# A change to a kernel

A Trainium2 kernel in raw Bass. Each change is traced through the code before it is run; then its result is given, and at the end why.

## The inputs

From the reference program:

~~~python
D_MODEL = 1024
BATCH = 1
SEQ = 512
DEPTH = 1
DEC_BATCH = 8
DEC_SEQ = 16
PAST_LEN = 256
CHUNK = 64
D_A = 512
A_GROUPS = 4
A_GROUP_DIM = D_A // A_GROUPS
GMLP_CHUNK = 128
D_B = 512
B_HEADS = 8
B_HEAD_DIM = D_B // B_HEADS
CONV_WIDTH = 4
LRU_C = 8.0
D_IN = 2 * D_A + 2 * D_B
D_MIX = D_A + D_B
PEER_HEADS = 8
N_KEYS = 128
N_EXPERTS = N_KEYS * N_KEYS
D_KEY = 256
D_HALF = D_KEY // 2
PEER_TOPK = 16
PEER_BLOCK = 128
EPS = 1e-6
kernel_name = "hybrid_gmlp_rglru_peer_stream_step"
_drawn_inputs = setup_inputs
def setup_inputs(seed: int = 0) -> dict:
    key = jax.random.key(seed)
    ks = jax.random.split(key, 32)
    f32 = jnp.float32
    nrm = lambda k, shape, s: jax.random.normal(k, shape, f32) * s
    gain = lambda k, shape: 1.0 + 0.01 * jax.random.normal(k, shape, f32)
    a0 = jax.random.uniform(ks[13], (DEPTH, D_B), f32, 0.9, 0.999) ** (1.0 / LRU_C)
    lam = jnp.log(a0) - jnp.log1p(-a0)
    return {
        "x_prompt": jax.random.normal(ks[0], (BATCH, SEQ, D_MODEL), f32),
        "x_sample": jax.random.normal(ks[1], (DEC_BATCH, DEC_SEQ, D_MODEL), f32),
        "state_conv": jax.random.normal(ks[2], (DEPTH, DEC_BATCH, CONV_WIDTH - 1, D_B), f32),
        "state_lru": 0.5 * jax.random.normal(ks[3], (DEPTH, DEC_BATCH, D_B), f32),
        "g_mix": gain(ks[4], (DEPTH, D_MODEL)),
        "w_in": nrm(ks[5], (DEPTH, D_MODEL, D_IN), D_MODEL ** -0.5),
        "g_v": gain(ks[6], (DEPTH, D_A)),
        "w_s": nrm(ks[7], (DEPTH, A_GROUPS, GMLP_CHUNK, GMLP_CHUNK), GMLP_CHUNK ** -0.5),
        "b_s": 1.0 + 0.1 * jax.random.normal(ks[8], (DEPTH, A_GROUPS, GMLP_CHUNK), f32),
        "conv_w": nrm(ks[9], (DEPTH, CONV_WIDTH, D_B), CONV_WIDTH ** -0.5),
        "conv_b": nrm(ks[10], (DEPTH, D_B), 0.02),
        "w_a": nrm(ks[11], (DEPTH, B_HEADS, B_HEAD_DIM, B_HEAD_DIM), B_HEAD_DIM ** -0.5),
        "b_a": nrm(ks[12], (DEPTH, D_B), 0.02),
        "w_i": nrm(ks[14], (DEPTH, B_HEADS, B_HEAD_DIM, B_HEAD_DIM), B_HEAD_DIM ** -0.5),
        "b_i": nrm(ks[15], (DEPTH, D_B), 0.02),
        "lam": lam,
        "g_out_a": gain(ks[16], (DEPTH, D_A)),
        "g_out_b": gain(ks[17], (DEPTH, D_B)),
        "w_out": nrm(ks[18], (DEPTH, D_MIX, D_MODEL), D_MIX ** -0.5),
        "g_ffn": gain(ks[19], (DEPTH, D_MODEL)),
        "w_q": nrm(ks[20], (DEPTH, D_MODEL, PEER_HEADS * D_KEY), D_MODEL ** -0.5),
        "k_sub1": nrm(ks[21], (DEPTH, N_KEYS, D_HALF), D_HALF ** -0.5),
        "k_sub2": nrm(ks[22], (DEPTH, N_KEYS, D_HALF), D_HALF ** -0.5),
        "u_tab": nrm(ks[23], (DEPTH, N_EXPERTS, D_MODEL), D_MODEL ** -0.5),
        "v_tab": nrm(ks[24], (DEPTH, N_EXPERTS, D_MODEL), PEER_HEADS ** -0.5),
        "g_final": gain(ks[25], (D_MODEL,)),
    }
def setup_inputs(seed=0):
    import zlib
    import numpy as np
    out = dict(_drawn_inputs(seed))
    spreads = {}
    factors = {'g_mix': 10.779,
     'g_v': 30.24,
     'b_a': 7.835,
     'b_i': 6.561,
     'g_out_a': 30.649,
     'g_out_b': 31.888,
     'g_ffn': 25.224,
     'g_final': 174.883,
     'conv_b': 3.157}
    for name, (base, spread) in spreads.items():
        noise = np.random.default_rng([zlib.crc32(name.encode()), seed]).standard_normal(out[name].shape)
        drawn = base * np.exp(spread * noise) if base else spread * noise
        out[name] = __import__('jax').numpy.asarray(drawn.astype(out[name].dtype))
    for name, factor in factors.items():
        out[name] = (out[name] * factor).astype(out[name].dtype)
    return out
~~~

## The kernel

This version passes the check below. Parts that the changes do not touch are left out, as marked.

~~~python
from contextlib import ExitStack
import concourse.bass as bass
from concourse import mybir
F32 = mybir.dt.float32
I32 = mybir.dt.int32
U32 = mybir.dt.uint32
ALU = mybir.AluOpType
ACT = mybir.ActivationFunctionType
AX_X = mybir.AxisListType.X
P = 128
D = 1024
DC = D // P
DH = 512
HC = DH // P
GROUPS = 4
TILES = 5
NB, NT = 8, 16
TAPS = 4
HIST = TAPS - 1
SEGS = NT + HIST
HEADS = 8
TOPK = 16
SLOTS = HEADS * TOPK
RING = 8
PAIRS = SLOTS // 2
CHOOSE_AT = [41 + 5 * (h // 2) + 2 * (h % 2) for h in range(HEADS - 1)] + [PAIRS - 1]
DIAGS = 4
PW = 256
PIECES = 12
NORMS = 9
EPS = 1e-6
LOWEST = -3.0e38
LRU_C = 8.0
COLS = {}
_at = 0
for _name, _n in (("g_mix", DC), ("g_a", HC), ("g_b", HC), ("conv_w", HC * TAPS), ("conv_b", HC), ("b_a", HC),
                  ("b_i", HC), ("lam", HC), ("bs_prompt", GROUPS), ("bs_sample", GROUPS)):
    COLS[_name] = (_at, _at + _n)
    _at += _n
NCOLS = _at
class When:
    def __init__(self, offset, reg=None):
        self.offset, self.reg = offset, reg
    def __call__(self, per, k):
        fixed = self.offset * per + k
        return fixed if self.reg is None else self.reg * per + fixed
class Steps:
    def __init__(self, eng, own, held):
        self.eng, self.own, self.held = eng, own, held
        self.per, self.count, self.last = 0, 0, None
    def after(self):
        if self.last is not None:
            self.eng.wait_ge(*self.last)
    def after_held(self):
        self.after()
        self.eng.sem_inc(self.held, 1)
    def step(self, ins, n):
        self.count += 1
        ins.then_inc(self.own, 1)
        self.last = (self.own, n(self.per, self.count))
    def gives(self, ins, sem, value):
        ins.then_inc(sem, 1)
        self.last = (sem, value)
def hybrid_layer(nc, x_all, cols, conv_state, lru_state, w_in, w_out, w_q, ws_t, w_a, w_i, keys_t, rows, experts,
                 y_all, v_rows, state_sample, state_prompt):
    with ExitStack() as ctx:
        def sb(name, shape, dt=F32):
            return ctx.enter_context(nc.sbuf_tensor(name, [P] + shape, dt))
        def sem(name):
            return ctx.enter_context(nc.semaphore(name))
# ... lines 71 to 74 left out
        h2n = sb("h2n", [D])
        x1 = sb("x1", [D])
        h2 = sb("h2", [D])
# ... lines 78 to 83 left out
        xbuf = sb("xbuf", [HC, NB * SEGS])
        xc = sb("xc", [HC, P])
        hl = ug[:].rearrange("p (m t) -> p m t", m=HC)
        g_ffn = sb("g_ffn", [D])
        g_fin = sb("g_fin", [D])
        g_v = sb("g_v", [DH])
# ... lines 90 to 92 left out
        keys = sb("keys", [2, P])
        ident = sb("ident", [P])
        ones = sb("ones", [2])
        iota_i = sb("iota_i", [TOPK], I32)
        iota = sb("iota", [TOPK])
# ... lines 98 to 101 left out
        carry = sb("carry", [HC, NB])
        cin = sb("cin", [HC, NB])
        last = sb("last", [HC, NB * (HIST + 1)])
# ... lines 105 to 131 left out
        ws_s = ring[:, 0, 0:GROUPS * P].rearrange("p (g n) -> p g n", g=GROUPS)
        accY = ctx.enter_context(nc.psum_tensor("accY", [P, 2, 512], F32))
        ps = [ctx.enter_context(nc.psum_tensor(f"psF{i}", [P, 512], F32)) for i in range(4)]
        pt = ctx.enter_context(nc.psum_tensor("psT", [P, 2, 512], F32))
        par_in = sem("par_in")
        rows_in = sem("rows_in")
        wq_in = sem("wq_in")
        ws_in = sem("ws_in")
        wsp_in = sem("wsp_in")
        wab_in = sem("wab_in")
        st_in = sem("st_in")
# ... lines 143 to 145 left out
        pool_set = sem("pool_set")
        dve_set = sem("dve_set")
        act_set = sem("act_set")
        dve_step = sem("dve_step")
# ... lines 150 to 170 left out
        yb_done = sem("yb_done")
        ybsq_done = sem("ybsq_done")
        ybT_done = sem("ybT_done")
        ssqb_done = sem("ssqb_done")
        x1_done = sem("x1_done")
        h2_done = sem("h2_done")
        q_done = sem("q_done")
        qT_done = sem("qT_done")
        sc_done = sem("sc_done")
        best_done = sem("best_done")
        soft_done = sem("soft_done")
        idx_ready = sem("idx_ready")
        xn_free = sem("xn_free")
        gat = [sem(f"gathered{r}") for r in range(RING)]
        dots = sem("dots")
        egelu = sem("egelu")
        diags = sem("diags")
        vdone = sem("vdone")
        y_taken = sem("y_taken")
        y_sq = sem("y_sq")
        y_ready = sem("y_ready")
        y_out = sem("y_out")
        v_out = sem("v_out")
        st_ready = sem("st_ready")
        st_out = sem("st_out")
        block = ctx.enter_context(nc.Block())
        def col(name, j=0, n=1):
            a = COLS[name][0] + j
            return par[:, a:a + n]
        def many(name, width):
            a, b = COLS[name]
            return par[:, a:b].unsqueeze(2).to_broadcast([P, b - a, width])
        uses = [len(range(r, SLOTS, RING)) for r in range(RING)]
        w_in_v = w_in.rearrange("(c p) n -> p c n", p=P)
# ... lines 205 to 209 left out
        def _(sp):
            def load_front(n):
                if n.offset or n.reg is not None:
                    sp.wait_ge(xn_free, n(1, 0))
                sp.dma_start(xn[:], x_all[bass.ds(n(P, 0), P), :]).then_inc(x_in, 16)
            def load_piece(n, k):
                if k >= 2 or n.offset or n.reg is not None:
                    sp.wait_ge(piece_done, n(PIECES, k - 1))
                sp.dma_start(wbuf[:, k % 2], pieces[k]).then_inc(w_in_s[k % 2], 16)
            def store_y(m):
                sp.wait_ge(y_ready, m(1, 1))
                sp.dma_start(y_all[bass.ds(m(P, 0), P), :], x1[:]).then_inc(y_out, 16)
            first = When(0)
            load_front(first)
            sp.dma_start(par[:], cols).then_inc(par_in, 16)
            load_piece(first, 0)
            load_piece(first, 1)
            for k in range(2, 8):
                load_piece(first, k)
            sp.wait_ge(v_done, 1)
            sp.dma_start(v_rows, vg[:]).then_inc(v_out, 16)
            for k in range(8, PIECES):
                load_piece(first, k)
            sp.dma_start(wq[:], w_q.rearrange("(c p) n -> p c n", p=P)).then_inc(wq_in, 16)
            sp.wait_ge(st_ready, 1)
            sp.dma_start(state_sample, last[:].rearrange("p m s -> p (m s)")).then_inc(st_out, 16)
            with sp.Fori(0, TILES - 1) as i:
                n, m = When(1, i), When(0, i)
                load_front(n)
                for k in range(PIECES):
                    load_piece(n, k)
                store_y(m)
            sp.wait_ge(st_ready, TILES)
            sp.dma_start(state_prompt, last[:].rearrange("p m s -> p (m s)")).then_inc(st_out, 16)
            store_y(When(TILES - 1))
            sp.wait_ge(v_out, 16)
            sp.wait_ge(st_out, 32)
            sp.wait_ge(y_out, 16 * TILES)
        @block.gpsimd
        def _(pool):
            nc.gpsimd.memset(eps[:], EPS).then_inc(eps_set, 1)
            nc.gpsimd.memset(ws_s, 0.0).then_inc(pool_set, 1)
            nc.gpsimd.memset(wab[:], 0.0).then_inc(pool_set, 1)
            nc.gpsimd.memset(wib[:], 0.0).then_inc(pool_set, 1)
            pool.wait_ge(pool_set, 3)
            for b in range(NB):
                pool.dma_start(ws_s[b * NT:(b + 1) * NT, :, b * NT:(b + 1) * NT],
                               ws_t[0:NT, :, 0:NT]).then_inc(ws_in, 16)
            for w, sbw in ((w_a, wab), (w_i, wib)):
                for e in range(2):
                    pool.dma_start(sbw[64 * e:64 * e + 64, :, 64 * e:64 * e + 64],
                                   w.rearrange("(m e) i j -> e i m j", e=2)[e]).then_inc(wab_in, 16)
            pool.dma_start(g_v[:], rows[0:1, 2 * D:2 * D + DH].to_broadcast([P, DH])).then_inc(rows_in, 16)
            pool.dma_start(ws[:], ws_t).then_inc(wsp_in, 16)
            pool.dma_start(xbuf[:].rearrange("p m (b s) -> p m b s", b=NB)[:, :, :, 0:HIST],
                           conv_state).then_inc(st_in, 16)
            pool.dma_start(carry[:], lru_state).then_inc(st_in, 16)
            pool.dma_start(g_ffn[:], rows[0:1, 0:D].to_broadcast([P, D])).then_inc(rows_in, 16)
            pool.dma_start(g_fin[:], rows[0:1, D:2 * D].to_broadcast([P, D])).then_inc(rows_in, 16)
            pool.dma_start(keys[:], keys_t).then_inc(rows_in, 16)
            nc.gpsimd.memset(ones[:], 1.0).then_inc(pool_set, 1)
            nc.gpsimd.iota(iota_i[:], [[1, TOPK]], 0, 0).then_inc(pool_set, 1)
            nc.gpsimd.memset(ident[:], 0.0).then_inc(pool_set, 1)
            pool.wait_ge(pool_set, 6)
            nc.gpsimd.affine_select(out=ident[:], in_=ident[:], compare_op=ALU.not_equal, fill=1.0, base=0,
                                    pattern=[[-1, P]], channel_multiplier=1).then_inc(pool_set, 1)
            pool.wait_ge(ws_in, 16 * NB)
            nc.gpsimd.affine_select(out=ws_s, in_=ws_s, compare_op=ALU.is_ge, fill=0.0, base=0,
                                    pattern=[[0, GROUPS], [1, P]], channel_multiplier=-1).then_inc(pool_set, 1)
            pool.wait_ge(wsp_in, 16)
            nc.gpsimd.affine_select(out=ws[:], in_=ws[:], compare_op=ALU.is_ge, fill=0.0, base=0,
                                    pattern=[[0, GROUPS], [1, P]], channel_multiplier=-1).then_inc(pool_set, 1)
            def gather_tile(m):
                for s in range(SLOTS):
                    if s % TOPK == 0:
                        pool.wait_ge(idx_ready, m(HEADS, s // TOPK + 1))
                        pool.sem_inc(pool_held, 1)
                    before = s - RING if s >= RING else s + (SLOTS - 1 - s) // RING * RING - SLOTS
                    pool.wait_ge(vdone, m(SLOTS, SLOTS + before + 1))
                    pool.sem_inc(pool_held, 1)
                    nc.gpsimd.indirect_dma_start(ring[:, s % RING], None, experts,
                                                 bass.IndirectOffsetOnAxis(ap=idc[:, s:s + 1], axis=0)
                                                 ).then_inc(gat[s % RING], 16)
            with pool.Fori(0, TILES) as i:
                gather_tile(When(0, i))
        @block.vector
        def _(v):
            st = Steps(v, dve_step, dve_held)
            V = nc.vector
# ... lines 299 to 317 left out
                v.wait_ge(dve_set, done)
                V.scalar_tensor_tensor(out=lt[:, 4], in0=lt[:, 4], scalar=1.0 / k, in1=lt[:, 3], op0=ALU.add,
                                       op1=ALU.mult).then_inc(dve_set, 1)
                done += 1
            v.wait_ge(dve_set, done)
            V.scalar_tensor_tensor(out=lt[:, 4], in0=lt[:, 4], scalar=1.0, in1=lt[:, 5], op0=ALU.add,
                                   op1=ALU.mult).then_inc(dve_set, 1)
            V.tensor_scalar(lt[:, 0], col("lam", 0, HC), 0.0, LRU_C, ALU.min, ALU.mult).then_inc(dve_set, 1)
            done += 2
            v.wait_ge(dve_set, done)
            V.scalar_tensor_tensor(out=lamc[:], in0=lt[:, 4], scalar=-2.0 * LRU_C, in1=lt[:, 0], op0=ALU.mult,
                                   op1=ALU.add).then_inc(dve_set, 1)
            v.wait_ge(pool_set, 7)
            V.tensor_copy(iota[:], iota_i[:]).then_inc(dve_set, 1)
            v.wait_ge(dve_set, done + 2)
            def rstd(n, j):
                st.step(V.reciprocal(rs[:, j:j + 1], rms[:, j:j + 1]), n)
            def front(p, n, sample):
                xs = xbuf[:].rearrange("p m (b s) -> p m b s", b=NB)
                def tap(m, k):
                    return xs[:, m, :, k:k + NT] if sample else xbuf[:, m, k:k + P]
                def seg(t):
                    return t.rearrange("p m (b s) -> p m b s", b=NB if sample else 1)
                if p == 1:
                    v.wait_ge(squares, n(NORMS, 2))
                    rstd(n, 0)
                    st.after()
                    st.gives(V.tensor_scalar(tmpA[:], xn[:], rs[:, 0:1], None, ALU.mult), h_done, n(1, 1))
                if p in (3, 35):
                    second = p == 35
                    v.wait_ge(turned, n(3, 3 if second else 1))
                    for b in range(2):
                        out = hT[:, 4 * b:4 * b + 4, :]
                        src = pt[:, b].rearrange("p (c t) -> p c t", c=4)
                        if second:
                            ins = V.tensor_copy(out, src)
                        else:
                            g = par[:, 4 * b:4 * b + 4].unsqueeze(2).to_broadcast([P, 4, P])
                            ins = V.tensor_tensor(out, src, g, ALU.mult)
                        if b == 0:
                            st.step(ins, n)
                        else:
                            st.gives(ins, hT_done, n(2, 2 if second else 1))
                if p == 7:
                    v.wait_ge(squares, n(NORMS, 4))
                    rstd(n, 1)
                    if sample:
                        v.wait_ge(rows_in, 64)
                    st.after()
                    st.gives(V.scalar_tensor_tensor(out=vg[:], in0=vg[:], scalar=rs[:, 1:2], in1=g_v[:], op0=ALU.mult,
# ... lines 368 to 387 left out
                if p == 13:
                    v.wait_ge(piece_done, n(PIECES, 6))
                    if sample:
                        v.wait_ge(st_in, 32)
                    for m in range(HC):
                        src = ps[2][:, m * P:(m + 1) * P]
# ... lines 394 to 518 left out
            def choose(h, n):
# ... lines 520 to 535 left out
                st.after()
                st.gives(V.tensor_scalar(nmax[:, h % 2:h % 2 + 1], top[:, 0:1], -1.0, None, ALU.mult), best_done,
                         n(HEADS, h + 1))
                st.step(V.tensor_scalar(selu[:, 0], sel[:], 4, None, ALU.logical_shift_right), n)
                st.step(V.tensor_scalar(selu[:, 1], sel[:], TOPK - 1, None, ALU.bitwise_and), n)
                st.after()
                st.step(V.tensor_copy(selfl[:], selu[:]), n)
                for half in range(2):
                    st.after()
                    st.step(V.tensor_tensor(eqm, selfl[:, half].unsqueeze(2).to_broadcast([P, TOPK, TOPK]),
                                            iota[:].unsqueeze(1).to_broadcast([P, TOPK, TOPK]), ALU.is_equal), n)
                    st.after()
                    st.step(V.tensor_tensor(eqm, eqm, idxf[:, half].unsqueeze(1).to_broadcast([P, TOPK, TOPK]),
                                            ALU.mult), n)
                    st.after()
                    st.step(V.tensor_reduce(e12[:, half], eqm, AX_X, ALU.add), n)
                st.after()
                st.gives(V.scalar_tensor_tensor(out=idc[:, h * TOPK:(h + 1) * TOPK], in0=e12[:, 0], scalar=float(P),
                                                in1=e12[:, 1], op0=ALU.mult, op1=ALU.add), idx_ready, n(HEADS, h + 1))
            def weights(h, n):
                v.wait_ge(soft_done, n(HEADS, h + 1))
                if n.offset or n.reg is not None:
                    v.wait_ge(diags, n(SLOTS, (h + 1) * TOPK))
                st.step(V.reciprocal(gsum[:, 2 + h % 2:3 + h % 2], gsum[:, h % 2:h % 2 + 1]), n)
                st.after()
                st.step(V.tensor_scalar(gc[:, h * TOPK:(h + 1) * TOPK], gexp[:, h % 2],
                                        gsum[:, 2 + h % 2:3 + h % 2], None, ALU.mult), n)
            def dot_pair(g, m):
                for s in (2 * g, 2 * g + 1):
                    v.wait_ge(gat[s % RING], m(16 * uses[s % RING], 16 * (s // RING + 1)))
                    if s % 2 == 0:
                        v.wait_ge(egelu, m(PAIRS, PAIRS + g - 3))
                    V.tensor_tensor_reduce(out=ring[:, s % RING, 0:D], in0=ring[:, s % RING, 0:D], in1=h2[:],
                                           scale=1.0, scalar=0.0, op0=ALU.mult, op1=ALU.add,
                                           accum_out=zt[:, s % 8:s % 8 + 1]).then_inc(dots, 1)
            def diag_pair(g, m):
                v.wait_ge(egelu, m(PAIRS, PAIRS + g + 1))
                for s in (2 * g, 2 * g + 1):
                    v.wait_ge(vdone, m(SLOTS, SLOTS + s - DIAGS + 1))
                    V.tensor_scalar(diag[:, s % DIAGS], ident[:], ge[:, s % 8:s % 8 + 1], gc[:, s:s + 1], ALU.mult,
                                    ALU.mult).then_inc(diags, 1)
            def adopt_h2(m):
                st.after()
                st.step(V.tensor_copy(h2[:], h2n[:]), m)
            def adopt_x(m):
                st.after()
                st.gives(V.tensor_copy(x1[:], xn[:]), xn_free, m(1, 1))
            def finish(m):
                v.wait_ge(vdone, m(SLOTS, 2 * SLOTS))
                V.tensor_tensor(x1[:], x1[:], accY[:].rearrange("p a b -> p (a b)"), ALU.add).then_inc(y_taken, 1)
                v.wait_ge(y_sq, m(2, 2))
                V.reciprocal(yrms[:, 2:3], yrms[:, 1:2]).then_inc(y_taken, 1)
                v.wait_ge(y_taken, m(2, 4))
                V.scalar_tensor_tensor(out=x1[:], in0=x1[:], scalar=yrms[:, 2:3], in1=g_fin[:], op0=ALU.mult,
                                       op1=ALU.mult).then_inc(y_ready, 1)
            first = When(0)
            for p in range(PAIRS):
                front(p, first, True)
            st.per = st.count + 0
            adopt_h2(first)
            weights(HEADS - 1, first)
            adopt_x(first)
            per = st.count
            st.per = per
            with v.Fori(0, TILES - 1) as i:
                n, m = When(1, i), When(0, i)
                st.count = 0
                for g in range(PAIRS):
                    dot_pair(g, m)
                    if g == 0:
                        st.last = (xn_free, n(1, 0))
                    diag_pair(g, m)
                    front(g, n, False)
                adopt_h2(n)
                weights(HEADS - 1, n)
                finish(m)
                v.wait_ge(y_out, m(16, 16))
                adopt_x(n)
                assert st.count == per, (st.count, per)
            m = When(TILES - 1)
            for g in range(PAIRS):
                dot_pair(g, m)
                diag_pair(g, m)
            finish(m)
        @block.scalar
        def _(a):
            st = Steps(a, act_step, act_held)
            A = nc.scalar
            a.sem_inc(egelu, PAIRS)
            a.wait_ge(eps_set, 1)
            a.wait_ge(dve_set, 3)
            A.activation(lt[:, 2], lt[:, 1], ACT.Exp).then_inc(act_set, 1)
            def mean_root(n, k, junk, src, j, width):
                A.activation(junk, src, ACT.Square, accum_out=ssq[:, j:j + 1]).then_inc(squares, 1)
                a.wait_ge(squares, n(NORMS, k))
                A.activation(rms[:, j:j + 1], ssq[:, j:j + 1], ACT.Sqrt, bias=eps[:, 0:1],
                             scale=1.0 / width).then_inc(squares, 1)
            def front(p, n):
                if p == 0:
                    a.wait_ge(x_in, n(16, 16))
                    mean_root(n, 1, tmpA[:], xn[:], 0, D)
                if p == 6:
                    a.wait_ge(piece_done, n(PIECES, 2))
                    A.activation(vg[:], ps[0][:], ACT.Gelu_apprx_tanh).then_inc(gelus, 1)
                    a.wait_ge(gelus, n(3, 1))
                    mean_root(n, 3, tmpB[:, 0:DH], vg[:], 1, DH)
                if p == 8:
                    a.wait_ge(piece_done, n(PIECES, 4))
                    A.activation(ug[:], ps[1][:], ACT.Gelu_apprx_tanh).then_inc(gelus, 1)
                if p == 11:
                    a.wait_ge(ya_done, n(1, 1))
                    mean_root(n, 5, tmpB[:, DH:D], ug[:], 2, DH)
                if p == 14:
                    a.wait_ge(piece_done, n(PIECES, 8))
                    A.activation(gg[:].rearrange("p m t -> p (m t)"), ps[3][:], ACT.Gelu_apprx_tanh).then_inc(gelus, 1)
                if p == 16:
                    a.wait_ge(gates_done, n(1, 1))
                    for j in range(2 * HC):
                        ins = A.activation(tmpA[:, j * P:(j + 1) * P], pt[:, j // HC, (j % HC) * P:(j % HC + 1) * P],
                                           ACT.Exp, bias=nbias[:, j:j + 1], scale=-1.0)
                    ins.then_inc(exps_done, 1)
                if p == 18:
                    a.wait_ge(rec_done, n(1, 1))
                    for f, o in ((ACT.Tanh, 0), (ACT.Exp, DH)):
                        for m in range(HC):
                            ins = A.activation(tmpB[:, o + m * P:o + (m + 1) * P], tmpA[:, m * P:(m + 1) * P], f,
                                               scale=lamc[:, m:m + 1])
                    ins.then_inc(decay_done, 1)
                if p == 23:
                    a.wait_ge(yb_done, n(1, 1))
                    A.activation(tmpA[:, 0:DH], hl.rearrange("p m t -> p (m t)"), ACT.Square).then_inc(ybsq_done, 1)
                if p == 20:
                    a.wait_ge(growth_done, n(1, 1))
                    A.activation(tmpB[:, 0:DH], tmpB[:, 0:DH], ACT.Sqrt, scale=-2.0).then_inc(root_done, 1)
                if p == 24:
                    a.wait_ge(ssqb_done, n(1, 1))
                    A.activation(rms[:, 3:4], pt[:, 1, 0:1], ACT.Sqrt, bias=eps[:, 0:1], scale=1.0 / DH
                                 ).then_inc(squares, 1)
                if p == 32:
                    a.wait_ge(x1_done, n(1, 1))
                    mean_root(n, 8, tmpB[:], xn[:], 4, D)
                for r in range(4):
                    if p == 38 + 5 * r:
                        a.wait_ge(q_done, n(4, r + 1))
                        if r >= 2:
                            a.wait_ge(sc_done, n(4, r - 1))
                        A.activation(qT[:, r % 2].rearrange("p q t -> p (q t)"), pt[:, r % 2], ACT.Copy
                                     ).then_inc(qT_done, 1)
                for h in range(HEADS):
                    if p == CHOOSE_AT[h]:
                        o = slice(h % 2, h % 2 + 1)
                        a.wait_ge(best_done, n(HEADS, h + 1))
                        A.activation(gexp[:, h % 2], best[:, h % 2], ACT.Exp, bias=nmax[:, o], accum_out=gsum[:, o]
                                     ).then_inc(soft_done, 1)
            def gelu_pair(g, m):
                a.wait_ge(dots, m(SLOTS, 2 * g + 2))
                o = 2 * g % 8
                a.wait_ge(diags, m(SLOTS, SLOTS + 2 * g - 6))
                A.activation(ge[:, o:o + 2], zt[:, o:o + 2], ACT.Gelu_apprx_tanh).then_inc(egelu, 1)
            def square_y(m):
                a.wait_ge(y_taken, m(2, 3))
                A.activation(tmpB[:], x1[:], ACT.Square, accum_out=yrms[:, 0:1]).then_inc(y_sq, 1)
                a.wait_ge(y_sq, m(2, 1))
                A.activation(yrms[:, 1:2], yrms[:, 0:1], ACT.Sqrt, bias=eps[:, 0:1], scale=1.0 / D
                             ).then_inc(y_sq, 1)
            for p in range(PAIRS):
                front(p, When(0))
            with a.Fori(0, TILES - 1) as i:
                n, m = When(1, i), When(0, i)
                for g in range(PAIRS):
                    gelu_pair(g, m)
                    front(g, n)
                square_y(m)
            m = When(TILES - 1)
            for g in range(PAIRS):
                gelu_pair(g, m)
            square_y(m)
        @block.tensor
        def _(t):
            T = nc.tensor
            def piece(n, k):
                if k == 0:
                    t.wait_ge(hT_done, n(2, 1))
                if k == 8:
                    t.wait_ge(squares, n(NORMS, 7))
                    t.wait_ge(yaT_done, n(1, 1))
                t.wait_ge(w_in_s[k % 2], n(PIECES // 2 * 16, 16 * (k // 2 + 1)))
                w = wbuf[:, k % 2]
                half = slice((k % 2) * PW, (k % 2 + 1) * PW)
                if k < 4:
                    for c in range(DC):
                        ins = T.matmul(ps[k // 2][:, half], hT[:, c], w[:, c], start=c == 0, stop=c == DC - 1)
                elif k < 8:
                    for m in range(PW // P):
                        o = (k % 2) * PW + m * P
                        for c in range(DC):
                            ins = T.matmul(ps[k // 2][:, o:o + P], w[:, c, m * P:(m + 1) * P], hT[:, c],
                                           start=c == 0, stop=c == DC - 1)
                else:
                    j = (k - 8) // 2
                    for c in range(HC):
                        T.matmul(ps[2 * j][:, half], vg[:, c * P:(c + 1) * P], w[:, c], start=c == 0,
                                 stop=c == HC - 1)
                    for c in range(HC):
                        ins = T.matmul(ps[2 * j + 1][:, half], xc[:, c], w[:, HC + c], start=c == 0,
                                       stop=c == HC - 1)
                ins.then_inc(piece_done, 1)
            def front(p, n, sample):
                if p in (2, 34):
                    src = tmpA if p == 2 else h2n
                    if p == 2:
                        t.wait_ge(h_done, n(1, 1))
                    else:
                        t.wait_ge(h2_done, n(1, 1))
                    if p == 2 and sample:
                        t.wait_ge(pool_set, 7)
                    for c in range(DC):
                        ins = T.transpose(pt[:, c // 4, (c % 4) * P:(c % 4 + 1) * P], src[:, c * P:(c + 1) * P],
                                          ident[:])
                    ins.then_inc(turned, 1)
                for pos, k in ((4, 0), (5, 1), (6, 2), (7, 3), (10, 4), (11, 5), (12, 6), (13, 7), (26, 8), (27, 9),
                               (29, 10), (30, 11)):
                    if p == pos:
                        piece(n, k)
                if p == 9:
                    t.wait_ge(v_done, n(1, 1))
                    if sample:
                        t.wait_ge(pool_set, 9)
                    for g in range(GROUPS):
                        ins = T.matmul(ps[0][:, g * P:(g + 1) * P], (ws_s if sample else ws)[:, g],
                                       vg[:, g * P:(g + 1) * P], start=True, stop=True)
                    ins.then_inc(spat_done, 1)
                if p == 11:
                    t.wait_ge(ya_done, n(1, 1))
                    for c in range(HC):
                        ins = T.transpose(pt[:, 0, c * P:(c + 1) * P], ug[:, c * P:(c + 1) * P], ident[:])
                    ins.then_inc(turned, 1)
                if p == 15:
                    t.wait_ge(xc_done, n(1, 1))
                    if sample:
                        t.wait_ge(wab_in, 64)
                    for j, w in enumerate((wab, wib)):
                        for m in range(HC):
                            ins = T.matmul(pt[:, j, m * P:(m + 1) * P], w[:, m], xc[:, m], start=True, stop=True)
                    ins.then_inc(gates_done, 1)
                if p == 24:
                    t.wait_ge(ybsq_done, n(1, 1))
                    for c in range(HC):
                        ins = T.matmul(pt[:, 1, 0:1], tmpA[:, c * P:(c + 1) * P], ones[:, 0:1], start=c == 0,
                                       stop=c == HC - 1)
                    ins.then_inc(ssqb_done, 1)
                    t.wait_ge(ybT_done, n(1, 1))
                for r in range(4):
                    if p in (36 + 5 * r, 37 + 5 * r):
                        first = p == 36 + 5 * r
                        if r == 0 and first:
                            t.wait_ge(hT_done, n(2, 2))
                            if sample:
                                t.wait_ge(wq_in, 16)
                        if r >= 2 and first:
                            t.wait_ge(qT_done, n(4, r - 1))
                        for q in (0, 1) if first else (2, 3):
                            for c in range(DC):
                                ins = T.matmul(pt[:, r % 2, q * P:(q + 1) * P],
                                               wq[:, c, (4 * r + q) * P:(4 * r + q + 1) * P], hT[:, c],
                                               start=c == 0, stop=c == DC - 1)
                        if not first:
                            ins.then_inc(q_done, 1)
                    if p == 39 + 5 * r:
                        t.wait_ge(qT_done, n(4, r + 1))
                        if sample and r == 0:
                            t.wait_ge(rows_in, 64)
                        for q in range(4):
                            ins = T.matmul(ps[r][:, q * P:(q + 1) * P], qT[:, r % 2, q], keys[:, q % 2], start=True,
                                           stop=True)
                        ins.then_inc(sc_done, 1)
            def weigh_pair(g, m):
                if g == 0:
                    t.wait_ge(y_taken, m(2, 1))
                for s in (2 * g, 2 * g + 1):
                    t.wait_ge(diags, m(SLOTS, SLOTS + s + 1))
                    for j in range(2):
                        ins = T.matmul(accY[:, j], diag[:, s % DIAGS], ring[:, s % RING, D + j * 512:D + (j + 1) * 512],
                                       start=s == 0, stop=s == SLOTS - 1)
                    ins.then_inc(vdone, 1)
            t.sem_inc(vdone, SLOTS)
            for p in range(PAIRS):
                front(p, When(0), True)
            with t.Fori(0, TILES - 1) as i:
                n, m = When(1, i), When(0, i)
                for g in range(PAIRS):
                    weigh_pair(g, m)
                    front(g, n, False)
            m = When(TILES - 1)
            for g in range(PAIRS):
                weigh_pair(g, m)
def kernel(**inputs):
    import numpy as np
    import concourse.bacc as bacc
    from concourse.bass_utils import run_bass_kernel_spmd
    a = {k: np.asarray(x) for k, x in inputs.items()}
    def by_channel(x):
        x = x.reshape(x.shape[:-1] + (x.shape[-1] // P, P))
        return np.moveaxis(x, (-1, -2), (0, 1)).reshape(P, -1)
    bs = a["b_s"][0].T
    cols = np.concatenate([
        by_channel(a["g_mix"][0]), by_channel(a["g_out_a"][0]), by_channel(a["g_out_b"][0]),
        by_channel(a["conv_w"][0]), by_channel(a["conv_b"][0]), by_channel(a["b_a"][0]), by_channel(a["b_i"][0]),
        by_channel(a["lam"][0]), bs, np.concatenate([bs[0:NT]] * NB, axis=0)], axis=1)
    feed = {
        "x_all": np.concatenate([a["x_sample"].reshape(NB * NT, D), a["x_prompt"].reshape(-1, D)], axis=0),
        "cols": cols,
        "conv_state": by_channel(a["state_conv"][0]).reshape(P, HC, NB, HIST),
        "lru_state": by_channel(a["state_lru"][0]).reshape(P, HC, NB),
        "w_in": a["w_in"][0], "w_out": a["w_out"][0], "w_q": a["w_q"][0],
        "ws_t": np.transpose(a["w_s"][0], (2, 0, 1)),
        "w_a": a["w_a"][0], "w_i": a["w_i"][0],
        "keys_t": np.stack([a["k_sub1"][0].T, a["k_sub2"][0].T], axis=1),
        "rows": np.concatenate([a["g_ffn"][0], a["g_final"], a["g_v"][0]])[None, :],
        "experts": np.concatenate([a["u_tab"][0], a["v_tab"][0]], axis=1),
    }
    feed = {k: np.ascontiguousarray(x) for k, x in feed.items()}
    nc = bacc.Bacc("TRN2", target_bir_lowering=False, num_devices=1)
    args = [nc.dram_tensor(k, x.shape, mybir.dt.from_np(x.dtype), kind="ExternalInput").ap() for k, x in feed.items()]
    outs = {"y_all": (TILES * P, D), "v_rows": (P, DH), "state_sample": (P, HC * NB * (HIST + 1)),
            "state_prompt": (P, HC * NB * (HIST + 1))}
    args += [nc.dram_tensor(k, s, F32, kind="ExternalOutput").ap() for k, s in outs.items()]
    hybrid_layer(nc, *args)
    got = run_bass_kernel_spmd(nc, [feed], core_ids=[0]).results[0]
    y = got["y_all"]
    ss = got["state_sample"].reshape(P, HC, NB * (HIST + 1))
    sp = got["state_prompt"].reshape(P, HC, NB * (HIST + 1))
    def channels(x):
        x = np.moveaxis(x, (1, 0), (-2, -1))
        return np.ascontiguousarray(x.reshape(x.shape[:-2] + (DH,)))
    conv_s = channels(ss[:, :, 0:NB * HIST].reshape(P, HC, NB, HIST))[None]
    lru_s = channels(ss[:, :, NB * HIST:])[None]
    conv_p = channels(sp[:, :, 0:HIST])[None, None]
    lru_p = channels(sp[:, :, HIST])[None, None]
    return (y[P:].reshape(1, -1, D), y[0:P].reshape(NB, NT, D), conv_p, lru_p, conv_s, lru_s,
            got["v_rows"].reshape(1, NB, NT, DH))
~~~

## The check

Each version is built for the chip and then run in the instruction-level simulator with its race detector on. The run must end, and the outputs must be finite and agree with the reference within bounds. A version can fail by a data race, a semaphore race, a deadlock, NaN or inf, wrong values, a read of memory that it has not written, or a refusal by the build. The simulator fills memory that was never written with NaN and refuses most reads of bytes that still belong to an earlier tile.

## Change 1, to the kernel above

~~~diff
--- before.py
+++ after.py
@@ -23,7 +23,10 @@
 SLOTS = HEADS * TOPK
 RING = 8
 PAIRS = SLOTS // 2
-CHOOSE_AT = [41 + 5 * (h // 2) + 2 * (h % 2) for h in range(HEADS - 1)] + [PAIRS - 1]
+LEAD = 4
+STEPS = PAIRS - LEAD
+EARLY = {45: 0, 47: 1, 49: 2, 51: 3}
+CHOOSE_AT = [41 + 5 * (h // 2) + 2 * (h % 2) for h in range(HEADS - 1)] + [PAIRS - LEAD - 1]
 DIAGS = 4
 PW = 256
 PIECES = 12
@@ -248,34 +251,34 @@
         @block.gpsimd
         def _(pool):
             nc.gpsimd.memset(eps[:], EPS).then_inc(eps_set, 1)
+            nc.gpsimd.memset(ident[:], 0.0).then_inc(pool_set, 1)
+            pool.wait_ge(pool_set, 1)
+            nc.gpsimd.affine_select(out=ident[:], in_=ident[:], compare_op=ALU.not_equal, fill=1.0, base=0,
+                                    pattern=[[-1, P]], channel_multiplier=1).then_inc(pool_set, 1)
+            nc.gpsimd.iota(iota_i[:], [[1, TOPK]], 0, 0).then_inc(pool_set, 1)
+            nc.gpsimd.memset(ones[:], 1.0).then_inc(pool_set, 1)
             nc.gpsimd.memset(ws_s, 0.0).then_inc(pool_set, 1)
             nc.gpsimd.memset(wab[:], 0.0).then_inc(pool_set, 1)
             nc.gpsimd.memset(wib[:], 0.0).then_inc(pool_set, 1)
-            pool.wait_ge(pool_set, 3)
+            pool.dma_start(g_v[:], rows[0:1, 2 * D:2 * D + DH].to_broadcast([P, DH])).then_inc(rows_in, 16)
+            pool.wait_ge(pool_set, 7)
             for b in range(NB):
                 pool.dma_start(ws_s[b * NT:(b + 1) * NT, :, b * NT:(b + 1) * NT],
                                ws_t[0:NT, :, 0:NT]).then_inc(ws_in, 16)
+            pool.wait_ge(ws_in, 16 * NB)
+            nc.gpsimd.affine_select(out=ws_s, in_=ws_s, compare_op=ALU.is_ge, fill=0.0, base=0,
+                                    pattern=[[0, GROUPS], [1, P]], channel_multiplier=-1).then_inc(pool_set, 1)
+            pool.dma_start(xbuf[:].rearrange("p m (b s) -> p m b s", b=NB)[:, :, :, 0:HIST],
+                           conv_state).then_inc(st_in, 16)
+            pool.dma_start(carry[:], lru_state).then_inc(st_in, 16)
             for w, sbw in ((w_a, wab), (w_i, wib)):
                 for e in range(2):
                     pool.dma_start(sbw[64 * e:64 * e + 64, :, 64 * e:64 * e + 64],
                                    w.rearrange("(m e) i j -> e i m j", e=2)[e]).then_inc(wab_in, 16)
-            pool.dma_start(g_v[:], rows[0:1, 2 * D:2 * D + DH].to_broadcast([P, DH])).then_inc(rows_in, 16)
+            pool.dma_start(g_ffn[:], rows[0:1, 0:D].to_broadcast([P, D])).then_inc(rows_in, 16)
+            pool.dma_start(keys[:], keys_t).then_inc(rows_in, 16)
+            pool.dma_start(g_fin[:], rows[0:1, D:2 * D].to_broadcast([P, D])).then_inc(rows_in, 16)
             pool.dma_start(ws[:], ws_t).then_inc(wsp_in, 16)
-            pool.dma_start(xbuf[:].rearrange("p m (b s) -> p m b s", b=NB)[:, :, :, 0:HIST],
-                           conv_state).then_inc(st_in, 16)
-            pool.dma_start(carry[:], lru_state).then_inc(st_in, 16)
-            pool.dma_start(g_ffn[:], rows[0:1, 0:D].to_broadcast([P, D])).then_inc(rows_in, 16)
-            pool.dma_start(g_fin[:], rows[0:1, D:2 * D].to_broadcast([P, D])).then_inc(rows_in, 16)
-            pool.dma_start(keys[:], keys_t).then_inc(rows_in, 16)
-            nc.gpsimd.memset(ones[:], 1.0).then_inc(pool_set, 1)
-            nc.gpsimd.iota(iota_i[:], [[1, TOPK]], 0, 0).then_inc(pool_set, 1)
-            nc.gpsimd.memset(ident[:], 0.0).then_inc(pool_set, 1)
-            pool.wait_ge(pool_set, 6)
-            nc.gpsimd.affine_select(out=ident[:], in_=ident[:], compare_op=ALU.not_equal, fill=1.0, base=0,
-                                    pattern=[[-1, P]], channel_multiplier=1).then_inc(pool_set, 1)
-            pool.wait_ge(ws_in, 16 * NB)
-            nc.gpsimd.affine_select(out=ws_s, in_=ws_s, compare_op=ALU.is_ge, fill=0.0, base=0,
-                                    pattern=[[0, GROUPS], [1, P]], channel_multiplier=-1).then_inc(pool_set, 1)
             pool.wait_ge(wsp_in, 16)
             nc.gpsimd.affine_select(out=ws[:], in_=ws[:], compare_op=ALU.is_ge, fill=0.0, base=0,
                                     pattern=[[0, GROUPS], [1, P]], channel_multiplier=-1).then_inc(pool_set, 1)
@@ -327,7 +330,7 @@
             v.wait_ge(dve_set, done)
             V.scalar_tensor_tensor(out=lamc[:], in0=lt[:, 4], scalar=-2.0 * LRU_C, in1=lt[:, 0], op0=ALU.mult,
                                    op1=ALU.add).then_inc(dve_set, 1)
-            v.wait_ge(pool_set, 7)
+            v.wait_ge(pool_set, 3)
             V.tensor_copy(iota[:], iota_i[:]).then_inc(dve_set, 1)
             v.wait_ge(dve_set, done + 2)
             def rstd(n, j):
@@ -580,43 +583,52 @@
             def adopt_x(m):
                 st.after()
                 st.gives(V.tensor_copy(x1[:], xn[:]), xn_free, m(1, 1))
-            def finish(m):
+            def take_y(m):
                 v.wait_ge(vdone, m(SLOTS, 2 * SLOTS))
                 V.tensor_tensor(x1[:], x1[:], accY[:].rearrange("p a b -> p (a b)"), ALU.add).then_inc(y_taken, 1)
+            def norm_y(m):
                 v.wait_ge(y_sq, m(2, 2))
                 V.reciprocal(yrms[:, 2:3], yrms[:, 1:2]).then_inc(y_taken, 1)
                 v.wait_ge(y_taken, m(2, 4))
                 V.scalar_tensor_tensor(out=x1[:], in0=x1[:], scalar=yrms[:, 2:3], in1=g_fin[:], op0=ALU.mult,
                                        op1=ALU.mult).then_inc(y_ready, 1)
             first = When(0)
-            for p in range(PAIRS):
+            for p in range(STEPS):
+                if p in EARLY:
+                    dot_pair(EARLY[p], first)
+                    diag_pair(EARLY[p], first)
                 front(p, first, True)
-            st.per = st.count + 0
-            adopt_h2(first)
+                if p == 34:
+                    adopt_h2(first)
             weights(HEADS - 1, first)
             adopt_x(first)
             per = st.count
             st.per = per
             with v.Fori(0, TILES - 1) as i:
                 n, m = When(1, i), When(0, i)
-                st.count = 0
-                for g in range(PAIRS):
+                st.count, st.last = 0, (xn_free, n(1, 0))
+                for g in range(LEAD, PAIRS):
                     dot_pair(g, m)
+                    diag_pair(g, m)
+                    front(g - LEAD, n, False)
+                adopt_h2(n)
+                for g in range(LEAD):
+                    dot_pair(g, n)
                     if g == 0:
-                        st.last = (xn_free, n(1, 0))
-                    diag_pair(g, m)
-                    front(g, n, False)
-                adopt_h2(n)
-                weights(HEADS - 1, n)
-                finish(m)
+                        weights(HEADS - 1, n)
+                        take_y(m)
+                    if g == 2:
+                        norm_y(m)
+                    diag_pair(g, n)
                 v.wait_ge(y_out, m(16, 16))
                 adopt_x(n)
                 assert st.count == per, (st.count, per)
             m = When(TILES - 1)
-            for g in range(PAIRS):
+            for g in range(LEAD, PAIRS):
                 dot_pair(g, m)
                 diag_pair(g, m)
-            finish(m)
+            take_y(m)
+            norm_y(m)
         @block.scalar
         def _(a):
             st = Steps(a, act_step, act_held)
@@ -698,16 +710,22 @@
                 a.wait_ge(y_sq, m(2, 1))
                 A.activation(yrms[:, 1:2], yrms[:, 0:1], ACT.Sqrt, bias=eps[:, 0:1], scale=1.0 / D
                              ).then_inc(y_sq, 1)
-            for p in range(PAIRS):
-                front(p, When(0))
+            first = When(0)
+            for p in range(STEPS):
+                if p in EARLY:
+                    gelu_pair(EARLY[p], first)
+                front(p, first)
             with a.Fori(0, TILES - 1) as i:
                 n, m = When(1, i), When(0, i)
-                for g in range(PAIRS):
+                for g in range(LEAD, PAIRS):
                     gelu_pair(g, m)
-                    front(g, n)
-                square_y(m)
+                    front(g - LEAD, n)
+                for g in range(LEAD):
+                    gelu_pair(g, n)
+                    if g == 0:
+                        square_y(m)
             m = When(TILES - 1)
-            for g in range(PAIRS):
+            for g in range(LEAD, PAIRS):
                 gelu_pair(g, m)
             square_y(m)
         @block.tensor
@@ -748,7 +766,7 @@
                     else:
                         t.wait_ge(h2_done, n(1, 1))
                     if p == 2 and sample:
-                        t.wait_ge(pool_set, 7)
+                        t.wait_ge(pool_set, 2)
                     for c in range(DC):
                         ins = T.transpose(pt[:, c // 4, (c % 4) * P:(c % 4 + 1) * P], src[:, c * P:(c + 1) * P],
                                           ident[:])
@@ -759,8 +777,7 @@
                         piece(n, k)
                 if p == 9:
                     t.wait_ge(v_done, n(1, 1))
-                    if sample:
-                        t.wait_ge(pool_set, 9)
+                    t.wait_ge(pool_set, 8 if sample else 9)
                     for g in range(GROUPS):
                         ins = T.matmul(ps[0][:, g * P:(g + 1) * P], (ws_s if sample else ws)[:, g],
                                        vg[:, g * P:(g + 1) * P], start=True, stop=True)
@@ -819,15 +836,20 @@
                                        start=s == 0, stop=s == SLOTS - 1)
                     ins.then_inc(vdone, 1)
             t.sem_inc(vdone, SLOTS)
-            for p in range(PAIRS):
-                front(p, When(0), True)
+            first = When(0)
+            for p in range(STEPS):
+                if p in EARLY:
+                    weigh_pair(EARLY[p], first)
+                front(p, first, True)
             with t.Fori(0, TILES - 1) as i:
                 n, m = When(1, i), When(0, i)
-                for g in range(PAIRS):
+                for g in range(LEAD, PAIRS):
                     weigh_pair(g, m)
-                    front(g, n, False)
+                    front(g - LEAD, n, False)
+                for g in range(LEAD):
+                    weigh_pair(g, n)
             m = When(TILES - 1)
-            for g in range(PAIRS):
+            for g in range(LEAD, PAIRS):
                 weigh_pair(g, m)
 def kernel(**inputs):
     import numpy as np
~~~

### Trace

1. Hunks in order.
 - Constants: `LEAD = 4`, `STEPS = 60`, `EARLY` (positions 45, 47, 49, 51 to pairs 0..3); last `CHOOSE_AT` goes from 63 to 59.
 - gpsimd set-up is reordered: new `pool_set` numbering, and the order of the `rows_in`, `st_in`, `wab_in` and `wsp_in` transfers changes.
 - vector: the iota wait goes from 7 to 3.
 - vector: `finish` is split into `take_y` and `norm_y`; `adopt_h2` moves; pairs 0..3 of the next tile run at the end of the loop body. Touches h2, x1, zt, diag, gc, `st.last`.
 - scalar: same rotation, with `square_y` after `gelu_pair(0, n)`.
 - tensor: pool waits become 2 and 8/9; weigh pairs rotate (accY, vdone).

2. Pool numbering. ident memset gives 1, `pool.wait_ge(pool_set, 1)`, ident select 2, iota 3, ones 4, `ws_s` 5, `wab` 6, `wib` 7, `ws_s` select 8, `ws` select 9. Could tensor's wait for 2 pass on something other than the ident select? The increments come from one engine whose queue the Trainium skill's PSUM page calls strict FIFO, so the second is the select's. Vector's 3 covers iota_i and also ident, which `diag_pair` reads. Tensor's 8 covers `ws_s` and ones (4), read at p 24. The prompt tiles' 9 covers `ws`. Closed.

3. Pool transfers. `pool.wait_ge(pool_set, 7)` precedes the writes into `ws_s`, `wab` and `wib`, so the zero fills are finished. `rows_in` still totals 64 and every printed wait asks for 64, so the swap of keys and g_fin is harmless. `st_in` totals 32 and `wab_in` 64 as before. Closed.

4. First tile. At p=34 `adopt_h2(first)` writes h2; `dot_pair(0, first)` comes at p=45. Slots 0..7 all belong to head 0, whose exp is at position 41. The vector lines that place `choose` and `weights` are left out, so the exact place of gc head 0 is not shown. Gather of slot 0 waits vdone ≥ 128-8+1 = 121, met by the initial 128; slot 8 waits 129, given by `weigh_pair(0, first)` at tensor p=45. Pairs 0..3 use exactly the eight ring slots, so none of them needs slot 8. Scalar has `gelu_pair` at the same positions. No cycle here.

5. Does `CHOOSE_AT` at 59 disturb the index buffer? In the loop, front(59, n) follows `dot_pair(63, m)`, which waited for gathers of slots 126 and 127; pairs 60..62 waited for 120..125. Head 7's offsets in idc have therefore been read. Heads 0..6 end at pair 55 or lower and are further behind. `weights(7, n)` waits diags ≥ 128(i+1)+128, which `diag_pair(63, m)` reaches earlier on the queue (the initial 128 is in left-out lines, implied by tensor's `SLOTS + s + 1`). Closed.

6. accY across tiles. `norm_y` waits `m(2, 4)` and `square_y` waits `m(2, 3)`, which imply an initial `y_taken` of 2 in left-out lines. Then `take_y(m)` gives 2i+3, and `weigh_pair(0, n)` waits 2(i+1)+1 = 2i+3. For i=0 that is 3, for i=2 it is 7. `take_y` waits vdone 128i+256, all of tile m. Tensor cannot overwrite accY before it is taken, and `take_y` stands before `diag_pair(0, n)` on vector, so no cycle arises.

7. Scalar against vector at the loop's end. Vector: dot 0, weights, `take_y`, diag 0, dot 1, diag 1, dot 2, `norm_y`, diag 2, dot 3, diag 3. Scalar: gelu 0, `square_y`, gelu 1, 2, 3. `square_y` needs only `take_y`; gelu 1 needs dot 1; `norm_y` needs `square_y`. All can run in that order. `adopt_x` waits y_out 16(i+1), after y_ready from `norm_y`. Closed.

8. Step counter. First pass: fronts, one adopt_h2, weights(7), adopt_x. Loop: the same set, so the assertion can hold. `st.last = (xn_free, i+1)` at the top is met by the preceding `adopt_x`. Closed.

9. h2 inside the loop. Vector now runs, back to back:
 `adopt_h2(n)`: `st.step(V.tensor_copy(h2[:], h2n[:]), m)`, which only increments dve_step;
 then `dot_pair(0, n)`: `V.tensor_tensor_reduce(... in1=h2[:] ...)`.
 Which wait stands between? `st.after()` in `adopt_h2` precedes the copy. `dot_pair` waits `gat[0]` ≥ 256(i+1)+16 and `egelu` ≥ 64(i+1)+61. Neither names dve_step.

10. Could either imply the copy's completion? The slot 0 gather waits `idx_ready` 8(i+1)+1, given by `choose(0, n)`, which stands before the copy, and vdone 128(i+1)+121, given by `weigh_pair(60, m)`, also fed from earlier vector work. egelu 64(i+1)+61 is pair 60 of tile m. All of these can be met before the copy starts. No other vector instruction lies between. The next `st.after()` is inside `weights(7, n)`, after the dots of slots 0 and 1.

11. Is queue order enough? The Trainium skill's VectorE page says the DRAIN does not make a same-engine read-after-write safe, and that the tail of a just-written tile is seen stale without a semaphore or an intervening op. Before the change, `weights(7)` followed `adopt_h2` directly, and its `st.after()` on the later reciprocal's count covered the copy before the next `dot_pair`. Moving the dot pair ahead of `weights` takes that cover away. The write of h2 and its read by the dot of slot 0 (and slot 1) are unordered on every trip, i = 0..3.

12. The opposite direction: `dot_pair(63, m)` reads h2 before the copy; `diag_pair(63, m)` waits egelu, which follows dots, so that read has finished. `take_y` against `adopt_x` on x1 is ordered through y_sq, y_ready and y_out. Only the read-after-write is open.

13. Weighing. No deadlock, space or operand fault follows from the printed lines. The missing wait between `adopt_h2(n)` and `dot_pair(0, n)` exists on every schedule and is met in the first loop trip, before any output could be compared. The forecast is that the race detector reports h2.

Verdict before the run: it fails with a data race (chance of passing: 7 in 100).

### Result

The version failed with a data race.

~~~text
RaceCondition: Single-core race (core 0)
READ(h2) without proper synchronization with prior op WRITE(h2) which is DVE instruction #1006, but this READ is only synchronized with DVE instructions through #1005.
Prior Instruction I-4172 : DVE TensorCopy wait:S[idx_ready]>=R[DVE_tmp_4169] out=[dt.float32@h2_set:[[1024, 128], [1, 1024]]] in=[dt.float32@h2n_set:[[1024, 128], [1, 1024]]]  update:S[dve_step]++1
Current Instruction I-4177 : DVE TENSOR_TENSOR_REDUCE wait:S[egelu]>=R[DVE_tmp_3892] out=[dt.float32@ring_set:[[16384, 128], [1, 1024]], dt.float32@zt_set:[[8, 128], [1, 1]]] in=[dt.float32@ring_set:[[16384, 128], [1, 1024]], dt.float32@h2_set:[[1024, 128], [1, 1024]], 0, 1] isa_opcode=174 verify=True op_name=TENSOR_TENSOR_REDUCE rd1_en=True subdim=0 shape=CustomDveShape.TTSS imm2=0.0 row=1 perf_max=0 stateful=False 
~~~

## Trying a fix

Steps 9 to 11 found this. The WRITE, DVE instruction #1006, is `adopt_h2(n)` updating `dve_step`; the READ, I-4177, is `dot_pair(0, n)`, ordered only through #1005. The dot must wait for the copy's own count; the first tile's copy at position 34 stands well ahead.

~~~diff
--- before.py
+++ after.py
@@ -613,4 +613,5 @@
                     front(g - LEAD, n, False)
                 adopt_h2(n)
+                st.after()
                 for g in range(LEAD):
                     dot_pair(g, n)
~~~

`st.after()` waits for the count that `adopt_h2(n)` has just recorded in `st.last`, so both dots of pair 0 and all later ones follow the copy. It adds no step, so the assertion on `per` is unaffected, and it waits only for earlier work on the same queue, so it closes no cycle. The remaining risk is a fault later in the rotated loop, in lines the first run never reached or in left-out ones. Chance of passing: 87 in 100.

The patched version passed the check.

The run confirms that the added `st.after()`, a wait for the copy's own `dve_step` count before `dot_pair(0, n)`, removes the reported race and that no other fault shows; the patched version was not run on a chip. It cures the fault and adds only the order of the later work on the Vector queue after that copy. For the first tile, "stands well ahead" is distance, not order: the waits that likely cover that copy are those of `choose`, whose call is left out.

## Why change 1 failed

The deciding rule, that on the Vector engine queue order without a wait or an explicit drain is no protection for a read directly behind the write, comes from the message and the Trainium skill's VectorE page. Before change 1 the `st.after()` inside `weights(HEADS - 1, n)` protected the dots. That page measured a stale tail when the tail is read at once; this read starts at the head of the copied tile, so whether this shape goes wrong on a chip is unclear (not run).

The trace in hindsight. The forecast was right, and steps 9 to 11 decided it. The counts 256(i+1)+16 for `gat[0]`, 64(i+1)+61 for `egelu` and 2i+3 for `y_taken` hold against the printed lines, given the initial values named below.

Step 4 leaves the place of gc head 0 open. Steps 5 and 6 infer from printed waits initial semaphore values that left-out lines set, and step 10 places `choose(0, n)` before the copy without a printed call. The message shows the copy waiting on `idx_ready`. The patched version passes with these parts untouched, so in the simulator those doubts did not become faults.

To carry over. When a block is moved ahead of another on the same engine's queue, check whether the block it overtakes held the only wait that covered an earlier write which the moved block reads.
